# A change to a kernel

A Trainium2 kernel in Tile. Each change is traced through the code before it is run; then its result is given, and at the end why.

## The inputs

From the reference program:

~~~python
D_MODEL = 1024
BATCH = 1
SEQ = 256
DEPTH = 1
HEAD_DIM = 64
N_HEADS_MOBA = 8
N_HEADS_SB = 8
W_MOBA = N_HEADS_MOBA * HEAD_DIM
W_SB = N_HEADS_SB * HEAD_DIM
MOBA_BLOCK = 256
MOBA_TOPK = 3
Q_CHUNK = 128
PEER_HEADS = 8
PEER_NKEYS = 128
PEER_N_EXPERTS = PEER_NKEYS * PEER_NKEYS
PEER_QDIM = 256
PEER_HALF = PEER_QDIM // 2
PEER_TOPK = 16
PEER_TOK_CHUNK = 128
RMS_EPS = 1e-6
IN_SPLITS = [W_MOBA, W_MOBA, W_MOBA, W_SB, W_SB, W_SB, D_MODEL, D_MODEL]
IN_WIDTH = sum(IN_SPLITS)
DEPTH_2 = 2
GRID_W = 64
CTX_LEN = 256
N_MIXERS = 3
FFN_HIDDEN = -(-8 * D_MODEL // (3 * 256)) * 256
CONV_WIDTH = 3
MLA_HEADS = D_MODEL // 64
MLA_Q_LORA = 3 * D_MODEL // 4
MLA_KV_LORA = D_MODEL // 4
MLA_NOPE = 64
MLA_ROPE = 32
MLA_V = 64
DIFF_HEADS = 8
DIFF_HEAD_DIM = D_MODEL // (2 * DIFF_HEADS)
ROPE_THETA = 10000.0
NORM_EPS = 1e-6
Q_BLOCK = 128
_drawn_inputs = setup_inputs
def setup_inputs(seed=0):
    out = dict(first_inputs(seed))
    for name, value in second_inputs(seed + 1).items():
        if name != "x":
            out[name + "_2"] = value
    return out
def setup_inputs(seed=0):
    import zlib
    import numpy as np
    out = dict(_drawn_inputs(seed))
    spreads = {}
    factors = {'norm1_g': 3.566,
     'norm2_g': 2.682,
     'final_norm_g': 4.859,
     'ctx_2': 4.269,
     'norm_mix_g_2': 4.061,
     'norm_ffn_g_2': 19.633,
     'conv_b_2': 32.649,
     'mla_q_norm_g_2': 31.418,
     'mla_kv_norm_g_2': 42.054,
     'mla_qn_nope_g_2': 41.968,
     'mla_qn_rope_g_2': 64.0,
     'mla_kn_nope_g_2': 51.268,
     'mla_kn_rope_g_2': 52.587}
    for name, (base, spread) in spreads.items():
        noise = np.random.default_rng([zlib.crc32(name.encode()), seed]).standard_normal(out[name].shape)
        drawn = base * np.exp(spread * noise) if base else spread * noise
        out[name] = jnp.asarray(drawn.astype(out[name].dtype))
    for name, factor in factors.items():
        out[name] = (out[name] * factor).astype(out[name].dtype)
    return out
~~~

## The kernel

This version passes the check below. Parts that the changes do not touch are left out, as marked.

~~~python
from contextlib import ExitStack
import numpy as np
import concourse.bass as bass
import concourse.tile as tile
from concourse import mybir
from concourse._compat import with_exitstack
F32 = mybir.dt.float32
F32R = mybir.dt.float32r
F16 = mybir.dt.float16
U32 = mybir.dt.uint32
AF = mybir.ActivationFunctionType
ALU = mybir.AluOpType
# ... lines 13 to 15 left out
P = 128
D = 1024
T = 256
KC = D // P
# ... lines 20 to 23 left out
C_ID = 0
# ... lines 25 to 57 left out
class Stream:
    def __init__(self, tc, pool, nraw, nsplit):
        self.tc, self.nc, self.pool = tc, tc.nc, pool
        self.reqs, self.raw, self.parts = [], {}, {}
# ... lines 62 to 78 left out
        t = self.pool.tile([P, D], F32, tag="raw", name=f"raw{i}", bufs=self.nraw)
# ... lines 80 to 85 left out
        self.raw[i] = (t[:, :a * b], v)
# ... lines 87 to 90 left out
    def _split(self, i, eng=None):
# ... lines 92 to 98 left out
        flat, _ = self.raw.pop(i)
# ... lines 100 to 129 left out
def tile_kernel(ctx: ExitStack, tc: tile.TileContext, I, out, cst, dbg=None):
    nc = tc.nc
    V, S, G, TE = nc.vector, nc.scalar, nc.gpsimd, nc.tensor
# ... lines 133 to 135 left out
    const = ctx.enter_context(tc.tile_pool(name="const", bufs=1))
    wpool = ctx.enter_context(tc.tile_pool(name="wpool", bufs=1))
    psum = ctx.enter_context(tc.tile_pool(name="psum", bufs=1, space=PSUM))
    dram = ctx.enter_context(tc.tile_pool(name="scratch", bufs=1, space=DRAM))
    W = Stream(tc, wpool, 4, 3)
    cnt = [0]
    def acc():
        cnt[0] += 1
        return psum.tile([P, 512], F32, tag="ps", name=f"acc{cnt[0]}", bufs=8)
    def misc():
        cnt[0] += 1
        return psum.tile([P, 512], F32, tag="ps", name=f"misc{cnt[0]}", bufs=8)
    def uid(s):
        cnt[0] += 1
        return f"{s}{cnt[0]}"
    mm = TE.matmul
# ... lines 152 to 202 left out
        mm(ps, lh, rh, start=first, stop=False)
        mm(ps, lh, rl, start=False, stop=False)
        mm(ps, ll, rh, start=False, stop=last)
    def s_mode(nk, ncols, xh, xl, N, evac, grp=512, lead=None):
        pb = 512 // N
        every_one = [slice(0, N)]
        for g in range(0, ncols, grp):
            gc = min(grp, ncols - g)
            nt = gc // P
            banks = [acc() for _ in range(nt // pb)]
            ps = [banks[n // pb][:, (n % pb) * N:(n % pb + 1) * N] for n in range(nt)]
            per = max(1, D // gc)
            tiles = list(range(0, nk, per))
            groups = [([k], every_one) for k in tiles]
            if lead and g == 0:
                groups[:3] = [(tiles[:3], lead[0])]
            for ks, some in groups:
                parts = W.take(len(ks)) if len(ks) > 1 else [W.next()]
                for cs in some:
                    if cs is some[-1] and len(some) > 1:
                        lead[1]()
                    for k0, (hi, lo) in zip(ks, parts):
                        for k in range(k0, min(nk, k0 + per)):
                            for n in range(nt):
                                c = slice(n * P, (n + 1) * P)
                                first = k == 0 and n % pb == 0 and cs is some[0]
                                last = k == nk - 1 and n % pb == pb - 1
                                mm(ps[n][:, cs], hi[:, k - k0, c], xh[:, k, cs], start=first, stop=False)
                                mm(ps[n][:, cs], hi[:, k - k0, c], xl[:, k, cs], start=False, stop=False)
                                mm(ps[n][:, cs], lo[:, k - k0, c], xh[:, k, cs], start=False, stop=last)
                yield
            for n in range(nt):
                evac(g // P + n, ps[n])
    def m_mode(nk, ncols, xh, xl, tts, evac, tail=2, again=0):
# ... lines 237 to 239 left out
        ps = {(t, h): acc() for t in tts for h, _ in nh}
# ... lines 241 to 251 left out
        for group, some, end in work:
            parts = W.take(len(group))
            for t in some:
                ts = slice(t * P, (t + 1) * P)
# ... lines 256 to 267 left out
    def run(gen, bg=None, n=1):
        for _ in gen:
            if bg is not None:
                advance(bg, n)
# ... lines 272 to 280 left out
    def advance(bg, n):
        adv[0] += n
        while adv[0] >= 1:
            adv[0] -= 1
            next(bg, None)
# ... lines 286 to 310 left out
    def drain(bg):
        for _ in bg:
            pass
    ct = const.tile([P, 256], F32, name="ct")
    ident = ct[:, C_ID:C_ID + P]
# ... lines 316 to 320 left out
    silu_c = const.tile([P, 2, KC], F32, name="silu_c")
    moddr = [dram.tile([2, 6 * D], F32, name=f"moddr{i}") for i in range(2)]
    modc = [const.tile([P, 96], F32, name=f"modc{i}") for i in range(2)]
    scl = [const.tile([P, 4, KC], F32, name=f"scl{i}") for i in range(2)]
    hdr = dram.tile([T, D], F32, name="hdr")
# ... lines 326 to 328 left out
    def row(pool, src, tag, bufs=1):
        r = pool.tile([P, D], F32, tag=tag, name=uid(tag), bufs=bufs)
        nc.gpsimd.dma_start(r, src.partition_broadcast(P))
        return r
    def inv_rms(ss, n, pool):
        V.tensor_scalar(ss, ss, 1.0 / n, EPS, op0=ALU.mult, op1=ALU.add)
        G.tensor_tensor(ss, ss, mhalf[:, :ss.shape[1]], op=ALU.pow)
    def norm_rows(pool, x, tag, mul=None, width=D, bufs=2, into=None, room=None):
        y = pool.tile([P, room or width], F32, tag=tag, name=uid(tag), bufs=bufs)[:, :width]
        ss = pool.tile([P, 1], F32, tag=tag + "s", name=uid(tag + "s"), bufs=4)
        S.activation(y, x, AF.Square, accum_out=ss)
        inv_rms(ss, width, pool)
        into = y if into is None else into
        if mul is None:
            V.tensor_scalar(into, x, ss, None, op0=ALU.mult)
        else:
            V.scalar_tensor_tensor(into, x, ss, mul, op0=ALU.mult, op1=ALU.mult)
        return into
    def row_norm(N_, x, tag, mul=None, peer=False):
        ss = N_.tile([P, len(x), 2], F32, name=uid("nss"))
        def part(t, h, room):
            S.activation(room, x[t][:, h:h + 512], AF.Square, accum_out=ss[:, t, h // 512:h // 512 + 1])
        def finish(t, begin=True, end=True):
            s = ss[:, t, :]
            if begin:
                V.tensor_tensor(s[:, 0:1], s[:, 0:1], s[:, 1:2], op=ALU.add)
                inv_rms(s[:, 0:1], D, N_)
            if not end:
                return None
            y = N_.tile([P, D], F32, tag=tag, name=uid(tag), bufs=2)
            if mul is None:
                V.tensor_scalar(y, x[t], s[:, 0:1], None, op0=ALU.mult)
            else:
                views = [(y, x[t], mul)]
                if peer:
                    i, m = (z.rearrange("p (a k i) -> p a k i", k=KC, a=4) for z in (x[t], mul))
                    o = y.rearrange("p (k a i) -> p a k i", k=KC, a=4)
                    views = [(o[:, a], i[:, a], m[:, a]) for a in range(4)]
                for o, i, m in views:
                    V.scalar_tensor_tensor(o, i, s[:, 0:1], m, op0=ALU.mult, op1=ALU.mult)
            return y
        return part, finish
    def transpose_rows(xn, t, nk, hi, lo, scale=None):
        ts = slice(t * P, (t + 1) * P)
        for k0 in range(0, nk, 4):
            kn = min(4, nk - k0)
            ps = misc()
            for k in range(kn):
                TE.transpose(ps[:, k * P:(k + 1) * P], xn[:, (k0 + k) * P:(k0 + k + 1) * P], ident)
            if scale is None:
                W.split_to(hi[:, k0:k0 + kn, ts], lo[:, k0:k0 + kn, ts],
                           ps[:, :kn * P].rearrange("p (k t) -> p k t", k=kn))
                continue
            for k in range(kn):
# ... lines 383 to 428 stand in the diff
        yield
    keep = ctx.enter_context(tc.tile_pool(name="keep", bufs=1))
    x2h = keep.tile([P, KC, T], F32R, tag="k0", name="x2h")
    x2l = keep.tile([P, KC, T], F32R, tag="k1", name="x2l")
    with ExitStack() as pa:
        A = pa.enter_context(tc.tile_pool(name="blk1", bufs=1))
        xt = [A.tile([P, D], F32, name=f"xt{t}") for t in range(2)]
        g1 = A.tile([P, D], F32, tag="grow", name="g1")
        nc.sync.dma_start(xt[0], x_in[0:P])
        nc.sync.dma_start(g1, I["norm1_g"][0].partition_broadcast(P))
        nc.scalar.dma_start(ct, cst[:, 0:256])
        nc.sync.dma_start(xt[1], x_in[P:T])
        xh = A.tile([P, KC, T], F32R, name="xh")
        xl = A.tile([P, KC, T], F32R, name="xl")
        with tc.manual_schedule(engines={V.engine, S.engine, G.engine}):
            S.preload_act_table_set("silu_and_others")
            xn = [norm_rows(A, xt[t], "xn", g1) for t in range(2)]
            W.prime(1)
            transpose_rows(xn[0], 0, KC, xh, xl)
            transpose_rows(xn[1], 1, KC, xh, xl)
            W.prime(3)
        rows = A.tile([88, P], F32, name="rows")
        r0 = 0
        for v in (I["c_2"], I["c_ctx_2"].rearrange("(a n) -> a n", a=1), I["conv_k_2"][0], I["conv_b_2"],
                  I["mla_q_norm_g_2"], I["mla_kv_norm_g_2"], I["norm_mix_g_2"], I["norm_ffn_g_2"]):
            n = v.shape[0] * v.shape[1] // P
            nc.sync.dma_start(rows[r0:r0 + n], v.rearrange("a (k p) -> (a k) p", p=P))
            r0 += n
        dist = A.tile([P, 384], F32, name="dist")
        nc.sync.dma_start(dist, cst[:, C_DIST:C_DIST + 384])
        trm = A.tile([P, 2 * P], F32, name="trm")
        nc.sync.dma_start(trm, cst[:, C_TRI:C_TRI + 2 * P])
        tri, maskd = trm[:, :P], trm[:, P:]
        ones = A.tile([P, P], F32, name="ones")
        V.memset(ones, 1.0)
        def prepared():
            ps = misc()
# ... lines 466 to 472 stand in the diff
        gt = {n: A.tile([P, KC, T], F32, name="gt" + n) for n in "ab"}
        oh = {n: A.tile([P, 4, T], F32R, name="oh" + n) for n in "ab"}
        ol = {n: A.tile([P, 4, T], F32R, name="ol" + n) for n in "ab"}
        def out_heads(n, c, ps):
            W.split_to(oh[n][:, c, :], ol[n][:, c, :], ps)
        def pair_values(n, c, w):
            po = misc()
            for s in range(2):
                for h in (2 * c, 2 * c + 1):
                    pr, vs = slice(h % 2 * 64, h % 2 * 64 + 64), slice(h * 64, h * 64 + 64)
                    if s == 0:
                        mm(po[pr, :T], vv[n][:, 0, vs], w[h][:, :T], start=True, stop=False)
                    else:
                        mm(po[pr, P:T], vv[n][:, 1, vs], w[h][:, T:], start=False, stop=True)
            out_heads(n, c, po[:, :T])
        def moba():
            sc, pt, st = {}, {}, {}
            def score(h):
                pr, c = slice(h % 2 * 64, h % 2 * 64 + 64), h // 2
                ps = misc()
                mm(ps[:, :P], qk["qa"][pr, c, :P], qk["ka"][pr, c, :P], start=True, stop=True)
                mm(ps[:, P:384], qk["qa"][pr, c, P:], qk["ka"][pr, c, :], start=True, stop=True)
                sc[h] = A.tile([P, 384], F32, tag="sc", name=f"sc{h}", bufs=3)
                st[h] = A.tile([P, 4], F32, tag="st", name=f"st{h}", bufs=4)
                V.scalar_tensor_tensor(sc[h], dist, 2.0 ** -(h + 1), ps[:, :384], op0=ALU.mult, op1=ALU.add)
                for i, r in enumerate((slice(0, P), slice(P, 384))):
                    V.tensor_reduce(st[h][:, i:i + 1], sc[h][:, r], axis=AX.X, op=ALU.max, negate=True)
                    S.activation(sc[h][:, r], sc[h][:, r], AF.Exp, bias=st[h][:, i:i + 1],
                                 accum_out=st[h][:, 2 + i:3 + i])
                V.reciprocal(st[h][:, 2:4], st[h][:, 2:4])
                for i, r in enumerate((slice(0, P), slice(P, 384))):
                    V.tensor_scalar(sc[h][:, r], sc[h][:, r], st[h][:, 2 + i:3 + i], None, op0=ALU.mult)
            def turn(h):
                ps = misc()
                for i in range(3):
                    TE.transpose(ps[:, i * P:(i + 1) * P], sc[h][:, i * P:(i + 1) * P], ident)
                pt[h] = A.tile([P, 384], F32, tag="pt", name=f"pt{h}", bufs=3)
# ... lines 510 to 513 left out
            yield from pipe(8, (0, score), (2, values), (1, turn))
        def stick():
# ... lines 516 to 518 left out
            def score(h):
                pr, c = slice(h % 2 * 64, h % 2 * 64 + 64), h // 2
                z = misc()
                mm(z[:, :T], qk["kb"][pr, c, :P], qk["qb"][pr, c, :], start=True, stop=True)
                mm(z[:, T:384], qk["kb"][pr, c, P:], qk["qb"][pr, c, P:], start=True, stop=True)
                z = z[:, :384]
                L[h] = A.tile([P, 384], F32, tag="sbL", name=f"sbL{h}", bufs=4)
                nl[h] = A.tile([P, 384], F32, tag="sbn", name=f"sbn{h}", bufs=2)
                S.activation(L[h], z, AF.Abs)
                S.activation(L[h], L[h], AF.Exp, scale=-1.0)
                S.activation(L[h], L[h], AF.Ln, bias=1.0)
                V.scalar_tensor_tensor(nl[h], z, 0.0, L[h], op0=ALU.max, op1=ALU.add)
                V.scalar_tensor_tensor(L[h], z, 0.0, L[h], op0=ALU.min, op1=ALU.subtract)
                V.tensor_tensor(diag(nl[h]), diag(nl[h]), md, op=ALU.mult)
            def suffix(h):
                sf = misc()
                mm(sf[:, :T], tri, nl[h][:, :T], start=True, stop=False)
                mm(sf[:, P:T], ones, nl[h][:, T:], start=False, stop=True)
                mm(sf[:, T:384], tri, nl[h][:, T:], start=True, stop=True)
                V.tensor_tensor(L[h], L[h], sf[:, :384], op=ALU.subtract)
                S.activation(L[h], L[h], AF.Exp)
                V.tensor_tensor(diag(L[h]), diag(L[h]), md, op=ALU.mult)
# ... lines 541 to 543 left out
            yield from pipe(8, (0, score), (2, values), (1, suffix))
        def project(n, bg):
            for x in "qk":
                sc = 0.125 if x == "q" else 1.0
                run(s_mode(8, 512, xh, xl, T, lambda i, ps:
                           S.activation(qk[x + n][:, i, :], ps, AF.Copy, scale=sc)), bg)
            run(m_mode(8, 512, xh, xl, (0, 1), lambda t, h, ps: S.copy(vv[n][:, t, :], ps)), bg)
        project("a", bg)
        tc.keep_in_program_order(S.preload_act_table_set("natural_log_exp_and_others"))
        ga = moba()
        project("b", both_of(ga, bg))
        gb = stick()
        bgs = both_of(ga, gb, bg)
        for n in "ab":
            run(s_mode(8, 1024, xh, xl, T, lambda i, ps: S.copy(gt[n][:, i, :], ps)), bgs)
        drain(ga)
        drain(gb)
        for n in "ab":
            S.activation(gt[n], gt[n], AF.Sigmoid)
        for n in "ab":
            run(s_mode(4, 1024, oh[n], ol[n], T, lambda i, ps, n=n:
                       V.tensor_tensor(gt[n][:, i, :], gt[n][:, i, :], ps, op=ALU.mult)), bg)
        g2 = row(A, I["norm2_g"][0], "grow")
        mh = A.tile([P, KC, T], F32R, name="mh")
        ml = A.tile([P, KC, T], F32R, name="ml")
        for k in range(KC):
            G.tensor_tensor(gt["a"][:, k, :], gt["a"][:, k, :], gt["b"][:, k, :], op=ALU.add)
            W.split_to(mh[:, k, :], ml[:, k, :], gt["a"][:, k, :])
        square, finish = row_norm(A, xt, "xn", g2, peer=True)
        xn = []
        def e_mix(t, h, ps):
            V.tensor_tensor(xt[t][:, h:h + 512], xt[t][:, h:h + 512], ps, op=ALU.add)
            square(t, h, ps)
            if (t, h) == (1, 0):
                finish(0, end=False)
            if (t, h) == (1, 512):
                xn.append(finish(0, begin=False))
        with tc.manual_schedule(engines={V.engine, S.engine, G.engine}):
            run(m_mode(8, 1024, mh, ml, (0, 1), e_mix), bg)
            for t in range(2):
                nc.sync.dma_start(hdr[t * P:(t + 1) * P], xt[t])
            xn.append(finish(1))
            W.prime(1, G)
            for t in range(2):
                transpose_rows(xn[t], t, KC, x2h, x2l)
# ... lines 589 to 595 stand in the diff
            tc.keep_in_program_order(nc.gpsimd.dma_start(hg[nm], I[f"mla_{nm}_g_2"][0].partition_broadcast(P)))
        yield
        V.scalar_tensor_tensor(hg["qn_nope"], hg["qn_nope"], 96.0 ** -0.5, hg["kn_nope"], op0=ALU.mult, op1=ALU.mult)
        V.tensor_scalar(hg["qn_rope"], hg["qn_rope"], 96.0 ** -0.5, None, op0=ALU.mult)
        yield
    res = ctx.enter_context(tc.tile_pool(name="res", bufs=1))
    with ExitStack() as pp:
        B0 = pp.enter_context(tc.tile_pool(name="peer0", bufs=1))
        a0 = [res.tile([P, 32, T], F32, tag="x0", name="a00")]
        ixt = []
        def blocks(j):
            raw = W.next().rearrange("p e (k i) -> p e k i", k=KC)
            c = (5 if j < 64 else 6) * P
            tr = [(G, slice(0, c), B0.tile([P, 3 * T], F32, tag="g", name=f"ut{j}", bufs=3)[:, :c]),
                  (V, slice(c, D), misc()[:, :D - c])]
            for _, c, x in tr:
                V.transpose(x.rearrange("p (k e i) -> p e k i", e=4, i=32), raw[:, :, c.start // P:c.stop // P])
            return tr
        def parted(j, tr):
            hi = wpool.tile([P, D], F32R, tag="whi", name=f"uhi{j}", bufs=3)
            lo = wpool.tile([P, D], F32R, tag="wlo", name=f"ulo{j}", bufs=3)
            for _, c, x in tr:
                S.activation(hi[:, c], x, AF.Copy)
            for eng, c, x in tr:
                eng.tensor_tensor(lo[:, c], x, hi[:, c].bitcast(F32), op=ALU.subtract)
            return hi, lo
        def u_part(j0, trs, dst, bg, n):
            j1 = j0 + 64
            trs.append(blocks(j0 + 2))
            ahead = [parted(j, trs.pop(0)) for j in range(j0, j0 + 2)]
            for j in range(j0, j1):
                hi, lo = ahead.pop(0)
                if j + 2 < j1:
                    ahead.append(parted(j + 2, trs.pop(0)))
                if j + 3 < j1:
                    trs.append(blocks(j + 3))
                advance(bg, n)
                ps = acc()
                for d in range(KC):
                    c = slice(d * P, (d + 1) * P)
                    prods(ps[:, :T], hi[:, c], lo[:, c], x2h[:, d, :], x2l[:, d, :], d == 0, d == KC - 1)
# ... lines 637 to 640 left out
            drain(bg)
        with ExitStack() as pr_:
            R = pr_.enter_context(tc.tile_pool(name="route", bufs=1))
            room = res.tile([P, 32, P], F32, tag="x1", name="room")
            skT = room[:, 0:16]
            def sub_keys():
                src = I["peer_sub_keys"][0].rearrange("h p n c -> n (h p) c")
                def load(c):
                    skr = room[:, 16 + c:20 + c]
                    nc.scalar.dma_start(skr, src[:, c:c + 4])
                    return skr
                loads = [load(0), load(4)]
                yield
                yield
                for c in range(0, 16, 4):
                    skr = loads.pop(0)
                    ps = misc()
                    for e in range(4):
                        TE.transpose(ps[:, e * P:(e + 1) * P], skr[:, e, :], ident)
                    S.copy(skT[:, c:c + 4, :], ps.rearrange("p (a b) -> p a b", a=4))
                    if c < 8:
                        loads.append(load(c + 8))
# ... lines 663 to 666 left out
            def q_evac(i, ps):
# ... lines 668 to 670 left out
                if i % 4 == 3:
                    for t in range(2):
                        ps = misc()
                        for e in range(4):
                            mm(ps[:, e * P:(e + 1) * P], qh[i - 3 + e][:, t * P:(t + 1) * P], skT[:, i - 3 + e, :],
# ... lines 676 to 690 left out
            def tops(q):
                for e in range(4 * q, 4 * q + 4):
                    for t in range(2):
                        yield from best(top[t][:, e], ti[t][:, e], sco[t][:, e, :], e % 2)
            def routing():
# ... lines 696 to 698 left out
                for t in range(2):
# ... lines 700 to 752 left out
                    ts = slice(t * P, (t + 1) * P)
# ... lines 754 to 779 left out
            def chosen():
# ... lines 781 to 786 left out
                yield from routing()
            ways = chosen()
            ahead = []
            W.eng = V
            for i, _ in enumerate(s_mode(8, 2048, x2h, x2l, T, q_evac)):
                W.eng = V if i % 5 == 4 else G
                advance(ways, 2)
                if i >= 15:
                    W.limit = W.i + P
                    ahead.append(blocks(0))
            ahead.append(blocks(1))
# ... lines 798 to 804 left out
            a0.append(res.tile([P, 32, T], F32, tag="x1", name="a01"))
            u_part(0, ahead, a0, bgr, 1)
            ahead = [blocks(64), blocks(65)]
        B1 = pp.enter_context(tc.tile_pool(name="peer1", bufs=1))
        a1 = [B1.tile([P, 32, T], F32, name=f"a1{w}") for w in range(2)]
        def gates(half, dst, H):
            p1, p2, pg = {}, {}, {}
            def hot(i):
# ... lines 813 to 821 left out
                for w in range(2):
                    V.tensor_tensor(p2[i][w], e2, tokens(2 + w, 64), op=ALU.mult)
                V.tensor_tensor(p1[i], tokens(1, P), count(0, P), op=ALU.is_equal)
            def outer(i):
                pg[i] = misc()
                for e in range(8):
                    a, t = divmod(e, 4)
                    for w in range(2):
                        mm(pg[i][:, e * 64:(e + 1) * 64], p1[i][:, a, :, t], p2[i][w][:, a, :, t],
                           start=w == 0, stop=w == 1)
            def apply(i):
                for w in range(2):
                    d = dst[w][:, :, 8 * i:8 * i + 8]
                    V.scalar_tensor_tensor(d, pg[i].rearrange("p (t j) -> p j t", t=8)[:, 32 * w:32 * w + 32, :],
                                           1.0 / GS, d, op0=ALU.mult, op1=ALU.mult)
            yield from pipe(T // 8, (1, outer), (2, apply), (0, hot), fine=True)
        def v_part(j0, src, bg, n, tail=0):
            js = list(range(j0, j0 + 64))
            cut = len(js) - tail
            for group in [[j] for j in js[:cut]] + ([js[cut:]] if tail else []):
                parts = W.take(len(group))
                gs = []
                for j in group:
                    g = B0.tile([P, 3, T], F32R, tag="g", name=f"g{j}", bufs=3)
                    gh, gl = g[:, 0], g[:, 1]
                    W.split_to(gh, gl, src[(j - j0) // 32][:, (j - j0) % 32, :])
                    gs.append((gh, gl))
                for t in range(2):
                    ts = slice(t * P, (t + 1) * P)
                    for j, (vh, vl), (gh, gl) in zip(group, parts, gs):
                        for h in range(2):
                            hs = slice(h * 512, (h + 1) * 512)
                            mm(ov[t][h], gh[:, ts], vh[:, 0, hs], start=j == 0, stop=False)
                            mm(ov[t][h], gh[:, ts], vl[:, 0, hs], start=False, stop=False)
                        for h in range(2):
                            hs = slice(h * 512, (h + 1) * 512)
                            mm(ov[t][h], gl[:, ts], vh[:, 0, hs], start=False, stop=j == P - 1)
                advance(bg, n)
        with tc.tile_pool(name="hot", bufs=1) as H:
            bgg = gates(0, a0, H)
            u_part(64, ahead, a1, bgg, 1.7)
            ov = [[acc() for _ in range(2)] for _ in range(2)]
            hk = [keep.tile([P, 2, D], F32, tag=f"k{w}", name=f"hk{w}") for w in range(2)]
# ... lines 865 to 867 left out
                nc.gpsimd.dma_start(hx[t], hdr[t * P:(t + 1) * P])
            bgg = gates(1, a1, H)
            v_part(0, a0, bgg, 1.7)
            drain(bgg)
        pi.close()
        def new_act():
            a = res.tile([P, 2, KC, 2 * T], F32R, tag="x0", name=uid("act"))
            return a[:, 0], a[:, 1]
        def normed(w, N_):
            return [norm_rows(N_, hx[2 * w + t], "yn") for t in range(2)]
        def modulated(i, s, w, act, N_, xn=None, trs=2):
            ah, al = act
            xn = xn or normed(w, N_)
            cs = slice(w * T, (w + 1) * T)
            for k0 in range(0, KC, 2):
                ps = misc()
                for k in range(2):
                    for t in range(2):
                        TE.transpose(ps[:, k * T + t * P:k * T + (t + 1) * P],
                                     xn[t][:, (k0 + k) * P:(k0 + k + 1) * P], ident)
                a = N_.tile([P, 2, T], F32, tag="trs", name=uid("trs"), bufs=trs)
                for k in range(2):
                    o = w * 48 + 24 * s + k0 + k
                    S.activation(a[:, k, :], ps[:, k * T:(k + 1) * T], AF.Identity,
                                 scale=scl[i][:, 2 * w + s, k0 + k:k0 + k + 1], bias=modc[i][:, o:o + 1])
                V.tensor_copy(ah[:, k0:k0 + 2, cs], a)
# ... lines 894 to 901 stand in the diff
        nc.gpsimd.dma_start(g, src.partition_broadcast(P))
        return g
    def mod_gates(i, s, ws):
        return {w: gate_rows(moddr[i][w, (3 * s + 2) * D:(3 * s + 3) * D]) for w in ws}
    fg = gate_rows(I["final_norm_g"])
    for t in range(2):
        for h in range(2):
            hs = slice(h * 512, (h + 1) * 512)
            V.tensor_tensor(hx[t][:, hs], hx[t][:, hs], ov[t][h], op=ALU.add)
        norm_rows(BP, hx[t], "yn", fg, into=hx[t])
        dump(f"x1_{t}", hx[t])
    BOTH = [slice(T, 2 * T), slice(0, T)]
    def residual(g):
        def evac(t, h, ps):
            n = ps.shape[1]
            V.tensor_tensor(ps, ps, g[t // 2][:, h:h + n], op=ALU.mult)
            V.tensor_tensor(hx[t][:, h:h + n], hx[t][:, h:h + n], ps, op=ALU.add)
        return evac
    square, finish = row_norm(BP, hx, "yn")
    ALL = (2, 3, 0, 1)
    def ffn(i, ws, then, xn):
        N = T * len(ws)
        act = new_act()
        lead = None
        if len(ws) > 1:
            modulated(i, 1, ws[0], act, BP, xn)
            lead = (BOTH, lambda: modulated(i, 1, ws[1], act, BP, [finish(0), finish(1)]))
        else:
            modulated(i, 1, ws[0], act, BP, xn)
        ah, al = (x[:, :, :N] for x in act)
        g = mod_gates(i, 1, ws)
# ... lines 933 to 941 stand in the diff
                def e_gate(n, ps):
                    sl[n] = F.tile([P, N], F32, tag="sl", name=uid("sl"), bufs=4)
                    S.activation(sl[n], ps, AF.Silu)
                def e_up(n, ps):
# ... lines 946 to 954 stand in the diff
                    run(m_mode(22, 512, fh, fl, ALL, lambda t, _, ps: (ev(t, h, ps), square(t, h, ps)),
                               again=6 if h else 0), then if h else None)
            else:
                run(m_mode(22, 1024, fh, fl, (0, 1), lambda t, h, ps: (ev(t, h, ps), then(t, h))))
    ah, al = act
    g = mod_gates(0, 0, (1, 0))
    with tc.tile_pool(name="conv", bufs=1) as C, tc.tile_pool(name="mod", bufs=1) as M:
        bg = second(M)
        bt = res.tile([P, 2, KC, 2 * T], F32R, tag="x1", name="bt")
        bh, bl = bt[:, 0], bt[:, 1]
        zt, yt = {}, {}
        def e_c(n, ps):
            zt[n] = C.tile([P, 2 * T], F32, tag="zt", name=uid("zt"), bufs=5)
            S.copy(zt[n], ps)
        def e_u(n, ps, f):
            c = 4 * f + n
            z = zt[n]
            V.tensor_tensor(z, z, ps, op=ALU.mult)
            y = yt[n] = C.tile([P, 2 * T], F32, tag="yt", name=uid("yt"), bufs=5)
            S.activation(y, z, AF.Identity, scale=col(24 + c), bias=col(40 + c))
            zv, yv = (x.rearrange("p (w t) -> p w t", w=2) for x in (z, y))
            V.scalar_tensor_tensor(yv[:, :, 1:], zv[:, :, :T - 1], col(16 + c), yv[:, :, 1:],
                                   op0=ALU.mult, op1=ALU.add)
            V.scalar_tensor_tensor(yv[:, :, :T - 1], zv[:, :, 1:], col(32 + c), yv[:, :, :T - 1],
                                   op0=ALU.mult, op1=ALU.add)
        def e_b(n, ps, f):
            c = 4 * f + n
            V.tensor_tensor(yt[n], yt[n], ps, op=ALU.mult)
# ... lines 983 to 991 stand in the diff
        def e_out(t, h, ps):
            ev(t, h, ps)
            square(t, h, ps)
            if (t, h) == (3, 512):
                xn.extend([finish(2), finish(3)])
        for h in (0, 512):
            run(m_mode(8, 512, bh, bl, ALL, lambda t, _, ps: e_out(t, h, ps)))
    early = {}
    def context():
        for _ in range(9):
            yield
        early["act"] = new_act()
        xn = [finish(2), finish(3)]
        yield
        yield
        modulated(1, 0, 1, early["act"], BP, xn)
        yield
        yield
        run(m_mode(8, 288, *early["act"], (2, 3), lambda t, h, ps: early.update({t: ps})))
        yield
    ffn(0, (1, 0), context(), xn)
    act = early["act"]
    ah, al = act
    kvc = BP.tile([P, 2, 2, T], F32R, tag="gate", name="kvc", bufs=2)
    for t in (2, 3):
        xn = norm_rows(BP, early[t][:, :256], "yn", None, 256, room=D)
        transpose_rows(xn, t - 2, 2, kvc[:, 0], kvc[:, 1], lambda k: col(54 + k))
    xn_lat = [finish(0), finish(1)]
    g = mod_gates(1, 0, (0,))
    with ExitStack() as pm:
        M = pm.enter_context(tc.tile_pool(name="mla", bufs=1))
        kT = res.tile([96, 16, 2 * T], F32, tag="x1", name="kT")
        def squares(N_, x, ws, tag):
            n, w = x.shape[1], x.shape[2]
            sq = N_.tile([P, n, w], F32, tag=tag, name=uid(tag), bufs=2)
            ss = N_.tile([P, len(ws), n], F32, tag=tag + "s", name=uid(tag + "s"), bufs=5)
            S.activation(sq, x, AF.Square)
            for i, (a, b) in enumerate(ws):
                V.tensor_reduce(ss[:, i, :], sq[:, :, a:b], axis=AX.X, op=ALU.add)
                V.tensor_scalar(ss[:, i, :], ss[:, i, :], 1.0 / (b - a), EPS, op0=ALU.mult, op1=ALU.add)
            sf = ss.rearrange("p a n -> p (a n)")
            G.tensor_tensor(sf, sf, mhalf[:, :sf.shape[1]], op=ALU.pow)
            return ss
        def times(y, x, ss, eng=V):
            n, w = x.shape[1], x.shape[2]
            eng.tensor_tensor(y, x, ss[:, :, None].to_broadcast([P, n, w]), op=ALU.mult)
        def gain(x, g, eng=V):
            n, w = x.shape[1], x.shape[2]
            eng.tensor_tensor(x, x, g[:, None, :].to_broadcast([P, n, w]), op=ALU.mult)
        def swapped(y, x, s):
            y, x, s = (v.rearrange("p n (b c r) -> p n b c r", b=2, c=2) for v in (y, x, s))
            n = x.shape[1]
            for c in range(2):
                sc = s[:, :, :, c, :]
                sc = sc if n == 1 else sc.to_broadcast([P, n, 2, 8])
                V.tensor_tensor(y[:, :, :, c, :], x[:, :, :, 1 - c, :], sc, op=ALU.mult)
        def rotate(N_, x, n, cs):
            tmp = N_.tile([P, n, 32], F32, tag=f"rot{n}", name=uid("rot"), bufs=2)
            swapped(tmp, x, cs[:, 1:2, :])
            V.tensor_tensor(x, x, cs[:, 0:1, :].to_broadcast([P, n, 32]), op=ALU.mult)
            V.tensor_tensor(x, x, tmp, op=ALU.add)
        qrope = M.tile([P, 2, 2, 32], F32, name="qrope")
        def heads_t(x, dst, hg0, t):
            ps = misc()
            for e in range(4):
                TE.transpose(ps[:96, e * P:(e + 1) * P], x[:, e, :], ident)
            S.copy(dst[:, hg0:hg0 + 4, t * P:(t + 1) * P], ps[:96, :].rearrange("p (e t) -> p e t", e=4))
        vn = M.tile([P, 4, 16, 64], F32, name="vn")
        E = pm.enter_context(tc.tile_pool(name="mlae", bufs=1))
        with tc.tile_pool(name="mlap", bufs=1) as N_:
            kv = [N_.tile([P, 288], F32, name=f"kv{t}") for t in range(2)]
            kp = [E.tile([P, 1, 32], F32, name=f"kp{t}") for t in range(4)]
            kvh = N_.tile([P, 2, T], F32R, name="kvh")
            kvl = N_.tile([P, 2, T], F32R, name="kvl")
# ... lines 1066 to 1072 left out
            def latent(t):
                xn = norm_rows(N_, kv[t][:, :256], "kvn", None, 256)
# ... lines 1075 to 1079 left out
            def later(f, g):
                for q, h, lag in ((stages[1], g, 4), (stages[0], f, 2)):
                    q.append(h)
                    if len(q) > lag:
                        q.pop(0)()
            def e_k(t, ps, g):
                p4 = ps.rearrange("p (e c) -> p e c", e=4)
                x = E.tile([P, 4, 96], F32, tag="hd", name=uid("kh"), bufs=6)
                ss = squares(E, p4[:, :, :64], [(0, 64)], "sqk")
                S.copy(vn[:, t, 4 * g:4 * g + 4, :], p4[:, :, 64:])
                G.tensor_copy(x[:, :, 64:], kp[t].to_broadcast([P, 4, 32]))
                later(lambda: times(x[:, :, :64], p4[:, :, :64], ss[:, 0, :]),
                      lambda: heads_t(x, kT, 4 * g, t))
            def e_q(t, ps, g):
                p4 = ps.rearrange("p (e c) -> p e c", e=4)
                x = E.tile([P, 4, 96], F32, tag="hd", name=uid("qhd"), bufs=6)
                ss = squares(E, p4, [(0, 64), (64, 96)], "sqq")
                def scale():
                    times(x[:, :, :64], p4[:, :, :64], ss[:, 0, :])
                    times(x[:, :, 64:], p4[:, :, 64:], ss[:, 1, :])
                    gain(x[:, :, :64], hg["qn_nope"], G)
# ... lines 1101 to 1186 left out
        ev = residual(g)
# ... lines 1188 to 1221 left out
~~~

## The check

Each version is built for the chip and then run in the instruction-level simulator with its race detector on. The run must end, and the outputs must be finite and agree with the reference within bounds. A version can fail by a data race, a semaphore race, a deadlock, NaN or inf, wrong values, a read of memory that it has not written, or a refusal by the build. The simulator fills memory that was never written with NaN and refuses most reads of bytes that still belong to an earlier tile. Tile gives a tile its slot at its first write; tiles of one tag take their slots in the order in which the code first writes them, while other ready work may be reordered; a deadlock over slots is found when the kernel is built.

## Change 1, to the kernel above

~~~diff
--- before.py
+++ after.py
@@ -383,46 +383,68 @@
                 S.activation(hi[:, k0 + k, ts], ps[:, k * P:(k + 1) * P], AF.Copy, scale=scale(k0 + k))
                 V.scalar_tensor_tensor(lo[:, k0 + k, ts], ps[:, k * P:(k + 1) * P], scale(k0 + k),
                                        hi[:, k0 + k, ts].bitcast(F32), op0=ALU.mult, op1=ALU.subtract)
-    def modulation(i, A):
-        cc = A.tile([P, KC, 32], F32, tag="cc", name=f"cc{i}")
-        V.memset(cc, 0.0)
+    def modulation(i, b, raw, ahead, acc, room, sel, cc=None):
+        ws = (0, 1) if i == 0 or b == 0 else (0,)
+        own = KC - 3 if cc is not None else KC
+        def load(n):
+            k, h = divmod(n, 2)
+            r = raw(n)
+            nc.gpsimd.dma_start(r, I["mod_w_2"][i, k * P:(k + 1) * P, b * 2048 + h * D:b * 2048 + (h + 1) * D])
+            return r
+        V.memset(sel, 0.0)
         for w in range(2):
-            V.tensor_copy(cc[:, :, w], silu_c[:, w])
-        mb = [A.tile([P, 512], F32, tag="mb", name=f"mb{i}{b}", bufs=2) for b in range(3)]
-        for b in range(3):
-            G.memset(mb[b], 0.0)
-            bias = I["mod_b_2"][i, b * 2048:(b + 1) * 2048].rearrange("(q n) -> q n", q=4)
-            for who in range(2):
-                d = nc.gpsimd.dma_start(mb[b][who:P:32, :], bias)
-                if i == b == who == 0:
-                    tc.keep_in_program_order(d)
-            ps = misc()
-            for k in range(KC):
-                rr = []
-                for h in range(2):
-                    r = A.tile([P, D], F32, tag="mraw", name=f"mraw{i}{b}{k}{h}", bufs=3)
-                    q = nc.sync if i == b == 0 and k < 1 else (nc.gpsimd, nc.scalar)[i]
-                    d = q.dma_start(r, I["mod_w_2"][i, k * P:(k + 1) * P,
-                                                b * 2048 + h * D:b * 2048 + (h + 1) * D])
-                    if i == b == 0 and k < 3:
-                        tc.keep_in_program_order(d)
-                    rr.append(r)
-                for q in range(4):
-                    mm(ps[q * 32:q * 32 + 32, :], cc[:, k, :], rr[q // 2][:, q % 2 * 512:(q % 2 + 1) * 512],
-                       start=k == 0, stop=k == KC - 1, tile_position=(0, q * 32))
-                yield
-            V.tensor_tensor(mb[b], mb[b], ps, op=ALU.add)
-            for who in range(2):
-                nc.gpsimd.dma_start(moddr[i][who, b * 2048:(b + 1) * 2048].rearrange("(q n) -> q n", q=4),
-                                    mb[b][who:P:32, :])
+            V.memset(sel[:, w, w:w + 1], 1.0)
+        loads = [load(n) for n in range(ahead)]
+        sums = [acc(w) for w in ws]
+        for n in range(2 * own):
+            k, h = divmod(n, 2)
+            r = loads.pop(0)
+            hs = slice(h * D, (h + 1) * D)
+            for w in ws:
+                o, c = sums[w][:, hs], silu_c[:, w, k:k + 1]
+                if k == 0:
+                    V.tensor_scalar(o, r, c, None, op0=ALU.mult)
+                else:
+                    V.scalar_tensor_tensor(o, r, c, o, op0=ALU.mult, op1=ALU.add)
+            if n + ahead < 2 * KC:
+                loads.append(load(n + ahead))
             yield
-        mr = A.tile([96, P], F32, tag="mr", name=f"mr{i}")
-        nc.gpsimd.dma_start(mr, moddr[i].rearrange("w (r p) -> (w r) p", p=P))
+        mb, mr = room()
+        G.memset(mb, 0.0)
+        bias = I["mod_b_2"][i, b * 2048:(b + 1) * 2048].rearrange("(q n) -> q n", q=4)
+        for w in ws:
+            nc.gpsimd.dma_start(mb[w:P:32, :], bias)
         ps = misc()
-        TE.transpose(ps[:, :96], mr, ident[:96, :96])
-        V.tensor_copy(modc[i], ps[:, :96])
-        for w in range(2):
-            for s, gcol in ((0, 56 + 8 * i), (1, 72 + 8 * i)):
+        for k in range(own, KC):
+            rr = []
+            for h in range(2):
+                n = 2 * k + h
+                rr.append(loads.pop(0))
+                if n + ahead < 2 * KC:
+                    loads.append(load(n + ahead))
+            for q in range(4):
+                mm(ps[q * 32:q * 32 + 32, :], cc[:, k, :], rr[q // 2][:, q % 2 * 512:(q % 2 + 1) * 512],
+                   start=k == own, stop=False, tile_position=(0, q * 32))
+            yield
+        for w in ws:
+            for q in range(4):
+                mm(ps[q * 32:q * 32 + 32, :], sel[:, w], sums[w][:, q * 512:(q + 1) * 512],
+                   start=w == 0 and own == KC, stop=w == ws[-1], tile_position=(0, q * 32))
+        V.tensor_tensor(mb, mb, ps, op=ALU.add)
+        for w in ws:
+            rows = moddr[i][w, b * 2048:(b + 1) * 2048]
+            nc.gpsimd.dma_start(rows.rearrange("(q n) -> q n", q=4), mb[w:P:32, :])
+            nc.gpsimd.dma_start(mr[16 * w:16 * w + 16], rows.rearrange("(r p) -> r p", p=P))
+        yield
+        yield
+        n = 16 * len(ws)
+        ps = misc()
+        TE.transpose(ps[:, :n], mr[:n], ident[:n, :n])
+        V.tensor_copy(modc[i].rearrange("p (w b r) -> p w b r", w=2, b=3)[:, :len(ws), b],
+                      ps[:, :n].rearrange("p (w r) -> p w r", r=16))
+        if b != 1:
+            s, gcol = (0, 56 + 8 * i) if b == 0 else (1, 72 + 8 * i)
+            for w in ws:
                 o = w * 48 + (3 * s + 1) * 8
                 V.scalar_tensor_tensor(scl[i][:, 2 * w + s, :], modc[i][:, o:o + 8], 1.0,
                                        cols[:, gcol:gcol + 8], op0=ALU.add, op1=ALU.mult)
@@ -466,7 +488,7 @@
             tc.keep_in_program_order(TE.transpose(ps[:, :88], rows, ident[:88, :88]))
             V.tensor_copy(cols, ps[:, :88])
             S.activation(silu_c.rearrange("p w k -> p (w k)"), cols[:, 0:16], AF.Silu)
-            yield from modulation(0, A)
+            yield
         bg = every(1.9, prepared())
         qk = {n: A.tile([P, 4, T], F32, name="qk" + n) for n in ("qa", "ka", "qb", "kb")}
         vv = {n: A.tile([P, 2, 512], F32, name="vv" + n) for n in "ab"}
@@ -589,7 +611,16 @@
             W.prime(3)
         drain(bg)
     def second(M):
-        yield from modulation(1, M)
+        cc = M.tile([P, KC, 32], F32, name="cc")
+        V.memset(cc, 0.0)
+        for w in range(2):
+            V.tensor_copy(cc[:, :, w], silu_c[:, w])
+        sel = M.tile([P, 2, 32], F32, name="sel")
+        for b in (1, 2):
+            yield from modulation(0, b, lambda n: M.tile([P, D], F32, tag="mraw", name=uid("mraw"), bufs=4), 4,
+                                  lambda w: M.tile([P, 2048], F32, tag=f"ms{w}", name=uid("ms")),
+                                  lambda: (M.tile([P, 512], F32, tag="mb", name=uid("mb")),
+                                           M.tile([32, P], F32, tag="mr", name=uid("mr"))), sel, cc)
         tc.keep_in_program_order(
             nc.gpsimd.dma_start(rope, cst[:, C_ROPE:C_ROPE + P].rearrange("p (t a r) -> p t a r", t=2, a=2)))
         for nm in hg:
@@ -894,8 +925,18 @@
                 V.tensor_tensor(al[:, k0:k0 + 2, cs], a, ah[:, k0:k0 + 2, cs].bitcast(F32), op=ALU.subtract)
         with tc.tile_pool(name="cn", bufs=1) as N_:
             act = new_act()
-            modulated(0, 0, 1, act, N_, trs=1)
-            v_part(64, a1, iter(()), 0, tail=3)
+            mem = res.tile([P, 8, D], F32, tag="x1", name="mem")
+            flat = mem.rearrange("p a b -> p (a b)")
+            mods = modulation(0, 0, lambda n: mem[:, n % 3], 3, lambda w: flat[:, (3 + 2 * w) * D:(5 + 2 * w) * D],
+                              lambda: (mem[:, 7, :512], mem[:32, 7, 512:512 + P]),
+                              mem[:, 7, 640:704].rearrange("p (w n) -> p w n", w=2))
+            def then():
+                yield from mods
+                modulated(0, 0, 1, act, N_, trs=1)
+                yield
+            mods_then = then()
+            v_part(64, a1, mods_then, 0.4, tail=3)
+            drain(mods_then)
     BP = ctx.enter_context(tc.tile_pool(name="blk2", bufs=1))
     def gate_rows(src):
         g = BP.tile([P, D], F32, tag="gate", name=uid("gate"), bufs=2)
@@ -933,9 +974,24 @@
         nb = 8 if N == 512 else 16
         with tc.tile_pool(name=f"ffn{i}", bufs=1) as F:
             f0 = res.tile([P, 2, nb, N], F32R, tag="x1", name=f"f0{i}")
-            f1 = F.tile([P, 2, 22 - nb, N], F32R, name=f"f1{i}")
+            f1 = F.tile([P, 2, 16 - nb, N], F32R, name=f"f1{i}") if nb < 16 else None
+            f2 = []
             def part(w):
-                return lambda k, ts: f0[:, w, k, ts] if k < nb else f1[:, w, k - nb, ts]
+                def chunk(k, ts):
+                    if k >= 16 and not f2:
+                        f2.append(F.tile([P, 2, 6, N], F32R, tag="f2", name=f"f2{i}"))
+                    return f0[:, w, k, ts] if k < nb else f1[:, w, k - nb, ts] if k < 16 else f2[0][:, w, k - 16, ts]
+                return chunk
+            def rows():
+                mem = F.tile([P, 2, 3, D], F32, tag="f2", name="mem1")
+                sel = BP.tile([P, 512], F32, tag="trs", name="sel1", bufs=2)[:, :64].rearrange("p (w n) -> p w n", w=2)
+                for b in range(3):
+                    free = [mem[:, 0, 2], mem[:, 1, 2], mem[:, 1, 0], mem[:, 1, 1]][:2 if b == 0 else 4]
+                    mb = BP.tile([P, 512], F32, tag="trs", name=uid("mb"), bufs=2)
+                    yield from modulation(1, b, lambda n: free[n % len(free)], len(free),
+                                          lambda w: mem[:, w, :2].rearrange("p a b -> p (a b)"),
+                                          lambda: (mb, free[0][:32, :P]), sel)
+            bg = rows() if i == 0 else iter(())
             fh, fl = part(0), part(1)
             for g0, gc in FG:
                 sl = {}
@@ -946,9 +1002,11 @@
                     c = g0 // P + n
                     V.tensor_tensor(sl[n], sl[n], ps, op=ALU.mult)
                     W.split_to(fh(c, slice(0, N)), fl(c, slice(0, N)), sl[n])
-                run(s_mode(8, gc, ah, al, N, e_gate, lead=lead if g0 == 0 else None))
+                run(s_mode(8, gc, ah, al, N, e_gate, lead=lead if g0 == 0 else None), bg, 1.75)
                 W.pinned = False
-                run(s_mode(8, gc, ah, al, N, e_up))
+                if g0 >= 2048:
+                    drain(bg)
+                run(s_mode(8, gc, ah, al, N, e_up), bg, 1.75)
             ev = residual(g)
             if i == 0:
                 for h in (0, 512):
@@ -983,9 +1041,9 @@
             W.split_to(bh[:, c, :], bl[:, c, :], yt[n])
         for f in range(2):
             run(s_mode(8, 512, ah, al, 2 * T, e_c,
-                       lead=None if f else (BOTH, lambda: modulated(0, 0, 0, act, BP))), bg, 1.4)
-            run(s_mode(8, 512, ah, al, 2 * T, lambda n, ps: e_u(n, ps, f)), bg, 1.4)
-            run(s_mode(8, 512, ah, al, 2 * T, lambda n, ps: e_b(n, ps, f)), bg, 1.4)
+                       lead=None if f else (BOTH, lambda: modulated(0, 0, 0, act, BP))), bg, 1.7)
+            run(s_mode(8, 512, ah, al, 2 * T, lambda n, ps: e_u(n, ps, f)), bg, 1.7)
+            run(s_mode(8, 512, ah, al, 2 * T, lambda n, ps: e_b(n, ps, f)), bg, 1.7)
         drain(bg)
         ev = residual(g)
         xn = []
~~~

### Trace

1. Hunks in order.
 - Hunk 383: `modulation` now handles one third `b` of the 6·D columns per call. It writes `sums`, `sel`, `mb`, `mr`, one `misc()` bank, `moddr[i][w, b*2048:(b+1)*2048]`, and parts of `modc[i]` and `scl[i]`.
 - Hunk 466: `prepared` no longer runs the modulation of layer 0.
 - Hunk 589: `second(M)` runs `modulation(0, b)` for b = 1 and 2, with tags `mraw` (4 buffers), `ms0`, `ms1`, `mb`, `mr`, plus `cc` and `sel`.
 - Hunk 894: `modulation(0, 0)` runs beside `v_part(64, ...)` inside `mem`, tag `x1`. The call `modulated(0, 0, 1)` moves into that background.
 - Hunk 933: `f1` shrinks and a tag `f2` appears, shared by `mem1` and the last six chunks. `rows()` runs `modulation(1, b)`.
 - Hunk 946: the s_mode runs receive `bg`, with a drain before the last two up groups.
 - Hunk 983: the advance rate goes from 1.4 to 1.7.

2. Arithmetic of `modulation(0, 0)`: `cc` is None, so own = 8 and n runs 0..15.
 - n = 0: k = 0, h = 0, and `sums[w][:, 0:1024]` is set by `tensor_scalar`.
 - n = 1 sets the other half.
 - n = 2..15 accumulate with `scalar_tensor_tensor`.
 - The matrix `sel[:, w]` is [128, 32] with only column w equal to one, so the matmul puts the partition sum in row 32q + w. `start=w == 0 and own == KC` opens each quadrant once and w = 1 adds. Four outputs of 512 columns on four quadrants cover 2048 values. This is right.

3. Do the pieces of `mem` overlap?
 - Loads use mem[:, 0..2]. The sums use flat 3D..5D and 5D..7D.
 - In row 7, `mb` takes 0:512, `mr` 512:640 and `sel` 640:704. They are disjoint.
 - At n = 0 load 3 goes to slot 0, just consumed. At n = 12 load 15 goes to slot 0, whose load 12 was just read. Tile orders the overwrite.
 - `mem` is 8·1024·4 = 32 KiB, equal to the old `a01` in `x1`. That tile's last reader is `v_part(0, a0, ...)`, which precedes it.

4. Mixed path in `second`: own = 5, ahead = 4.
 - V handles n = 0..9, leaving loads 10..13 live.
 - At k = 5 the code pops tile 10 and calls load(14), then pops 11 and calls load(15), before the matmuls that read 10 and 11. Do four slots deadlock? Load 14 needs the slot of tile 10. Tile 10's readers need only tiles 10 and 11, `cc` and the bank, and none of these waits for load 14. The scheduler may place those ready matmuls first, and no manual schedule encloses the region. It closes.
 - `start=k == own` opens the groups at k = 5 and the `sel` matmuls continue with start False, so all eight k contribute.

5. Column layout: `modc[i]` viewed as (w, b, r) has 16 columns per b.
 - Shift s = 0 uses 0..7 and scale 8..15, both in b = 0.
 - Shift s = 1 uses 24..31, in b = 1. Scale s = 1 uses 32..39, in b = 2. `if b != 1` writes `scl` for exactly those.
 - `modulated(0, 0, 1)` comes after `yield from mods`, so its `modc` and `scl` exist.

6. Gates are read from DRAM, not from `modc`: `gate_rows(moddr[i][w, (3 * s + 2) * D:(3 * s + 3) * D])`. Which third holds them?
 - For i = 0, s = 0 the slice is 2048:3072, which lies in b = 1 (2048:4096).
 - For s = 1 it is 5120:6144, in b = 2.

 Who writes 2048:3072 of `moddr[0]` before the first reader? The first reader is the unchanged line `g = mod_gates(0, 0, (1, 0))`, placed above `with tc.tile_pool(name="conv", bufs=1) as C`. The only writer is `modulation(0, 1, ...)`, reached from `bg = second(M)` inside that `with` and advanced by the first conv run. Before the change, `prepared` wrote all three thirds and `drain(bg)` finished them in block 1. That writer is gone, and `modulation(0, 0)` fills only 0:2048.

7. Can scheduling rescue this? Tile derives dependencies from traced order. The gate DMA is traced first, so it has no producer to wait for. The later `nc.gpsimd.dma_start(rows.rearrange(...), mb[w:P:32, :])` becomes a write after a read, ordered behind the gate load. Both `gate` tiles, for w = 1 and w = 0, therefore copy 1024 DRAM values that nothing wrote. `ev = residual(g)` then multiplies every mixer output by them. No printed line reloads `g` after the drain, and hunk 983 keeps `ev = residual(g)` as it is.

8. Layer 1: `rows()` is drained before the last two up groups, so all gates and shifts exist before `context()` and `mod_gates(1, 0, (0,))`.
 - For b = 1 and 2 only w = 0 is computed. Readers of w = 1 use only `modulated(1, 0, 1)`, which needs b = 0. This holds.
 - The `trs` tag has two slots: `sel1` keeps one and successive `mb` tiles reuse the other. Slots come from a free pool. The lead's `modulated` runs before the first yield, hence before `rows` starts.

9. Space.
 - `f1` is 32 KiB and `f2` 24 KiB, the old 56 KiB, and `mem1` is 24 KiB.
 - Pool `mod` grows to 16 + 16 + 2 + 0.5 + 1 + 0.25 = 35.75 KiB. With about 40 for `wpool`, 16 `keep`, 64 `res`, about 20 `blk2` and 20 `conv`, it is near 196 KiB plus small constants, under 208. Some allocations are left out, so the exact total cannot be formed.

10. PSUM: `v_part` holds four accumulator banks, and the background adds one bank for `ps` and one at a time for `modulated`, within eight. `mb + ps` reads one PSUM tensor, which is legal on V.

11. Weighing: the arithmetic, slot reuse and layer 1 order hold. The fault certain on every schedule is the gate load of `moddr[0][:, 2048:3072]` before its only writer. The simulator's NaN fill makes those gates NaN if the read itself is not reported. The forecast names the earliest event, the read of never-written memory, with NaN downstream as the alternative label.

Verdict before the run: it reads memory that it has not written, or goes out of bounds (chance of passing: 4 in 100).

### Result

The version produced NaN or inf.

~~~text
NonfiniteError: moddr0_71 has 131072 nan elements, 100%
~~~

## Trying a fix

Steps 6 and 7 found it. `moddr0_71` is `moddr[0]`, and 131072 is 128 · 1024, one `gate_rows` broadcast of columns 2048:3072, all unwritten. The gate load must be traced after `drain(bg)`, when `second(M)` has written that third, and before `residual(g)`.

~~~diff
--- before.py
+++ after.py
@@ -1016,5 +1016,4 @@
                 run(m_mode(22, 1024, fh, fl, (0, 1), lambda t, h, ps: (ev(t, h, ps), then(t, h))))
     ah, al = act
-    g = mod_gates(0, 0, (1, 0))
     with tc.tile_pool(name="conv", bufs=1) as C, tc.tile_pool(name="mod", bufs=1) as M:
         bg = second(M)
@@ -1046,4 +1045,5 @@
             run(s_mode(8, 512, ah, al, 2 * T, lambda n, ps: e_b(n, ps, f)), bg, 1.7)
         drain(bg)
+        g = mod_gates(0, 0, (1, 0))
         ev = residual(g)
         xn = []
~~~

The two gate loads now follow every write of `moddr[0]` in traced order, so each waits for its producer. They still use the two `gate` slots of `BP`, and nothing between the old and new places reads `g`, so no space is added. The later gate loads already follow their drains. The remaining risk is a second fault behind the NaN. Chance of passing: 81 in 100.

The patched version passed the check.

The run confirms that the moved load cures the NaN and that nothing hidden behind it fails this check; no chip ran the patched version. The patch adds only the order that the data needs. It keeps the rest of the change. Rates such as 1.7 and the `f2` sharing passed only as part of the whole, so no hunk is proven alone.

## Why change 1 failed

The deciding rule is Tile's, which tracks dependencies in traced order: a read waits only for a write traced before it. Before the change, `yield from modulation(0, A)` in `prepared`, followed by `drain(bg)`, wrote all three thirds ahead of the gate load.

A chip would be harmed too: no instruction writes those bytes before the load, so stale DRAM contents would become the gates (not run).

The trace in hindsight. Steps 6 and 7 decided the case and hold: the slice, its sole writer in `second(M)`, and the missing dependency. At least one statement is false. Step 1 counts one `misc()` bank in `modulation`; the code calls `ps = misc()` twice, once for the sums and once for the transpose, which does not bear on the failure. Step 11 is right that the read of never-written memory comes first. The verdict missed only the label: the read was not refused as unwritten, and the check reported the NaN in `moddr0_71` itself. The sizes in step 9 recount correctly, though its total rests on left-out allocations. Step 4 leaned on scheduler freedom for four `mraw` buffers, a guess about the builder; the patched version keeps that code and passes, so the doubt over a build deadlock is settled.

To carry over. When a change splits one producer into parts that run at different times, list every reader of the shared tile by the range it reads and check that the part writing that range is traced before the reader, including readers on lines the diff leaves alone.
